# A change to a kernel

A Trainium2 kernel in raw Bass. Each change is traced through the code before it is run; then its result is given, and at the end why.

## The inputs

From the reference program:

~~~python
D_MODEL = 1024
BATCH = 1
SEQ = 256
DEPTH = 2
MLSTM_INNER = 2 * D_MODEL
MLSTM_HEADS = 4
MLSTM_HEAD_DIM = MLSTM_INNER // MLSTM_HEADS
MLSTM_CONV = 4
QKV_BLOCK = 4
MLSTM_CHUNK = 128
S5_GROUP = 16
S5_GROUPS = D_MODEL // S5_GROUP
S5_STATE = 64
S5_CHUNK = 128
DT_MIN = 0.001
DT_MAX = 0.1
D_FF = 2816
N_EXPERTS = 8
TOP_K = 2
N_EVEN = (DEPTH + 1) // 2
N_ODD = DEPTH // 2
DEEPNORM_ALPHA = (2 * DEPTH) ** 0.25
DEEPNORM_BETA = (8 * DEPTH) ** -0.25
LN_EPS = 1e-5
GRID_W = 64
CTX_LEN = 256
N_MIXERS = 3
EPS = 1e-6
ROPE_BASE = 10000.0
Q_BLOCK = 128
N_MOD = 6
MLA_HEADS = 8
MLA_NOPE = 128
MLA_ROPE = 64
MLA_V = 128
MLA_Q_RANK = 384
MLA_KV_RANK = 256
HG_HEADS = 8
HG_DK = D_MODEL // HG_HEADS
HG_DV = D_MODEL // HG_HEADS
HG_CHUNK = 64
DF_HEADS = 8
DF_DQK = D_MODEL // (2 * DF_HEADS)
DF_DV = 2 * DF_DQK
D_FF_2 = -(-(8 * D_MODEL) // (3 * 256)) * 256
N_MLA = (DEPTH + N_MIXERS - 1) // N_MIXERS
N_HG = (DEPTH + N_MIXERS - 2) // N_MIXERS
N_DF = DEPTH // N_MIXERS
def setup_inputs(seed=0):
    out = dict(first_inputs(seed))
    for name, value in second_inputs(seed + 1).items():
        if name != "x":
            out[name + "_2"] = value
    return out
def setup_inputs(seed=0):
    import zlib
    import numpy as np
    out = dict(_drawn_inputs(seed))
    spreads = {}
    factors = {'ada_b': 3.279,
     'ln_mix_g': 2.729,
     'ln_mix_b': 2.83,
     'ln_ffn_g': 2.924,
     'ln_ffn_b': 2.824,
     'mlstm_conv_b': 6.962,
     'mlstm_norm_w': 8.0,
     'mlstm_skip': 8.0,
     's5_lambda_re': 64.0,
     's5_lambda_im': 40.512,
     's5_b_re': 64.0,
     's5_b_im': 64.0,
     's5_c_re': 46.016,
     's5_c_im': 64.0,
     's5_log_dt': 55.424,
     's5_b_glu': 6.132,
     'norm1_w_2': 7.053,
     'norm2_w_2': 6.452,
     'mla_q_norm_w_2': 8.0,
     'mla_kv_norm_w_2': 8.0,
     'mla_qn_w_2': 8.0,
     'mla_qr_w_2': 8.0,
     'mla_kn_w_2': 8.0,
     'mla_kr_w_2': 8.0,
     'hg_o_norm_w_2': 27.082}
    for name, (base, spread) in spreads.items():
        noise = np.random.default_rng([zlib.crc32(name.encode()), seed]).standard_normal(out[name].shape)
        drawn = base * np.exp(spread * noise) if base else spread * noise
        out[name] = jnp.asarray(drawn.astype(out[name].dtype))
    for name, factor in factors.items():
        out[name] = (out[name] * factor).astype(out[name].dtype)
    return out
~~~

## The kernel

This version passes the check below. Parts that the changes do not touch are left out, as marked.

~~~python
from contextlib import ExitStack
import numpy as np
import concourse.bass as bass
from concourse import mybir
P = 128
F32 = mybir.dt.float32
ALU = mybir.AluOpType
ACT = mybir.ActivationFunctionType
AX = mybir.AxisListType
D = 1024
T = 256
DC = D // P
# ... lines 13 to 15 left out
DI = 2 * D
IC = DI // P
NH = 4
DH = DI // NH
HC = DH // P
# ... lines 21 to 34 left out
RING = 6
SLOT = 2048
NB = 4
BANK = 512
LEVELS = [64, 32, 16, 8, 4, 2, 1]
ADA_STAGES = {"a": (0, 6), "b": (6, 18), "c": (24, 24)}
def shape_constants():
    p = np.arange(P)
    parts = {}
    def put(name, a):
        full = np.zeros((P, a.shape[1]), np.float32)
        full[: a.shape[0]] = a
        parts[name] = full
    put("ident", np.eye(P))
    put("ones", np.ones((P, P)))
    put("block4", (p[:, None] // 4 == np.arange(32)[None]).astype(np.float32))
# ... lines 51 to 56 stand in the diff
    rows = T // 64
    row = np.repeat(np.arange(rows, dtype=np.float32), 64)
    col = np.tile(np.arange(64, dtype=np.float32), rows)
    inv = np.power(np.float32(10000.0), -np.arange(0, 32, 2, dtype=np.float32) / np.float32(32)).astype(np.float32)
    ar, ac = row[:, None] * inv, col[:, None] * inv
# ... lines 62 to 75 left out
    masks.append(np.eye(P, dtype=bool))
    put("levels", np.concatenate(masks, 1).astype(np.float32))
    put("earlier", (p[:, None] < p[None]).astype(np.float32))
    put("slots", np.tile(p[None], (P, 1)))
# ... lines 80 to 127 left out
ATTN_SEQ = attention_sequence()
TILES = [("ada_a", 12), ("m_in", 16), ("ada_b", 36), ("m_out", 8), ("ffn0", 3 * FSTEPS), ("ada_c", 48), ("glu", 8),
# ... lines 130 to 137 stand in the diff
        ("moe", 2 * FSTEPS * NE), ("ln3", 2), ("ctxT", 4), ("rms0", 1),
        ("mla_seq", len(MLA_SEQ)), ("rope", AH + 1), ("attn", len(ATTN_SEQ)), ("mla_o", 8), ("rms1", 1),
# ... lines 140 to 142 left out
def build_program(nc, w, const, out):
    _, cols = shape_constants()
    tile_of, job_of = reserve(TILES), reserve(JOBS)
    with ExitStack() as ctx:
        signals = {}
        def S(name):
            if name not in signals:
                signals[name] = ctx.enter_context(nc.semaphore(name))
            return signals[name]
        def sb(name, shape, scope=ctx):
            return scope.enter_context(nc.sbuf_tensor(name, shape, F32))
        loaded = [S(f"slot_loaded{i}") for i in range(RING)]
        tile_begun = S("tile_begun")
        bank_full = [S(f"bank_full{i}") for i in range(NB)]
        bank_out = [S(f"bank_out{i}") for i in range(NB)]
        psum = ctx.enter_context(nc.psum_tensor("psum", [P, 8, BANK], F32))
        ring = sb("ring", [P, RING, SLOT])
        cst = sb("cst", [P, const.shape[1] - 2 * P])
        prow = sb("prow", [P, 5, P])
        par = sb("par", [P, 5 * P])
        xT = sb("xT", [P, DC, T])
# ... lines 164 to 167 left out
        stat = sb("stat", [P, 2, T])
        zeros = sb("zeros", [P, P])
        router_w = sb("router_w", [P, DC, NE])
        one = sb("one", [P, 3])
        ln_eps, rms_eps = one[:, 1:2], one[:, 2:3]
        def c_(name):
            a, b = cols[name]
            return cst[:, a:b]
        ident, ones = c_("ident"), c_("ones")
# ... lines 177 to 180 left out
        def wait_tile(pe, t, it=None, per=0):
            pe.wait_ge(loaded[t % RING], val(16 * (t // RING + 1), it, 16 * (per // RING)))
        def wait_free(pe, j, it=None, per=0):
            if it is not None or j // NB > 0:
                pe.wait_ge(bank_out[j % NB], val(j // NB, it, per // NB))
        def wait_full(eng, j, it=None, per=0):
            eng.wait_ge(bank_full[j % NB], val(j // NB + 1, it, per // NB))
        def full(ins, j):
            ins.then_inc(bank_full[j % NB], 1)
        def out_of(ins, j):
            ins.then_inc(bank_out[j % NB], 1)
        def wait_out(eng, j, it=None, per=0):
            eng.wait_ge(bank_out[j % NB], val(j // NB + 1, it, per // NB))
        def bank(j):
            return psum[:, j % NB, :]
# ... lines 196 to 248 left out
        def col(name, k=0, n=1):
            a = prow_at[name] + k
            return par[:, a:a + n]
        act_in = sb("act_in", [P, DC, T])
        first = ctx.enter_context(ExitStack())
        xm = sb("xm", [P, IC, T + 4], first)
        zs = sb("zs", [P, IC, T], first)
        work = ExitStack()
        xc = sb("xc", [P, IC, T], work)
        qk = sb("qk", [P, IC, 2, T], work)
        vbuf = sb("vbuf", [P, 2, DI], work)
        bd = sb("bd", [P, 3, IC, P], work)
        qkv_small = sb("qkv_small", [P, 3, IC, 4], work)
        wgates = sb("wgates", [P, 3 * IC, 2 * NH], work)
# ... lines 263 to 270 stand in the diff
        nm = bd[:, 0].rearrange("p c o -> p (c o)").rearrange("p (h k t) -> p h k t", h=NH, k=2)
# ... lines 272 to 277 stand in the diff
        hid = zs[:, 0:4].rearrange("p (b a) t -> p b a t", a=2)
        sil = zs[:, 4:8].rearrange("p (b a) t -> p b a t", a=2)
# ... lines 280 to 379 left out
        def _(sp):
            def load(t, width, shape, src, it=None, per=0):
                if it is not None or t >= RING:
                    sp.wait_ge(tile_begun, val(t - RING + 2, it, per))
# ... lines 384 to 386 left out
                sp.dma_start(dst, src).then_inc(loaded[t % RING], 16)
            def load_cols(t, mat, n0, n, k0=0, kc=DC, it=None, per=0):
                src = mat[k0 * P:(k0 + kc) * P].rearrange("(c p) n -> p c n", p=P)[:, :, bass.ds(n0, n)]
                load(t, kc * n, [("p (c n) -> p c n", dict(c=kc))], src, it, per)
# ... lines 391 to 415 left out
            def stage_prep():
                sp.dma_start(cst[:], const[:, 0:cst.shape[1]]).then_inc(S("params_in"), 16)
# ... lines 418 to 421 left out
                for i, name in enumerate(("mlstm_wq", "mlstm_wk", "mlstm_wv")):
                    src = w[name][0].rearrange("(c n) i o -> (n i) c o", n=32)
                    sp.dma_start(qkv_small[:, i], src).then_inc(S("mlstm_small_in"), 16)
                sp.dma_start(wgates[:], w["mlstm_w_gates"][0].rearrange("(c p) g -> p c g", p=P)
                             ).then_inc(S("mlstm_small_in"), 16)
            def stage_ada0():
                ada(tile_of["ada_a"], w["ada_w"][0], 0, 12)
            def stage_mlstm():
                t0 = tile_of["m_in"]
                for j in range(16):
                    load_cols(t0 + j, w["mlstm_w_in"][0], 256 * j, 256)
                ada(tile_of["ada_b"], w["ada_w"][0], 12 * 256, 12)
# ... lines 434 to 440 stand in the diff
            def stage_s5():
                sp.dma_start(order_[:], const[:, cst.shape[1]:].rearrange("p (i s) -> p i s", i=2)
# ... lines 443 to 445 left out
                t0, glu = tile_of["glu"], w["s5_w_glu"][0]
# ... lines 447 to 478 left out
            def stage_ffn2():
                t0 = tile_of["ffn2"]
# ... lines 481 to 485 left out
                for i in range(12):
                    k0 = 4 * (i % 6)
# ... lines 488 to 518 left out
        def _(pe):
            def mm_pair(t, j, src, kc=DC, start=True, stop_=True, it=None, per_t=0, per_j=0, width=256):
# ... lines 521 to 523 left out
                for n in range(2):
                    for k in range(kc):
# ... lines 526 to 528 left out
                        if n == 0 and k == 0:
                            last.then_inc(tile_begun, 1)
                full(last, j)
            def stats(j, src, n, width=T, rows=P):
                wait_free(pe, j)
                for k in range(n):
                    last = pe.matmul(bank(j)[0:rows, 0:width], ones[0:rows, 0:rows], src(k), start=k == 0, stop=k == n - 1)
                full(last, j)
# ... lines 537 to 543 left out
            def ada_columns(stage, s, n):
                pe.wait_ge(S("mod_rows_out"), ADA_STAGES[stage][0] + s + 1)
# ... lines 546 to 551 left out
            def ada_step(stage, s, who, n):
# ... lines 553 to 562 left out
                for k in range(DC):
# ... lines 564 to 567 left out
                    if k in (0, DC - 1):
                        last.then_inc(tile_begun, 1)
# ... lines 570 to 576 left out
            def ffn(name, steps, ready):
                hid = ffn_bufs[name][0]
                t0, j0 = tile_of[name], job_of[name]
# ... lines 580 to 585 left out
                def down(t, i, it, last_step=False):
                    wait_tile(pe, t, it, 6)
                    wait_out(pe, j0 + 2 * i + 1, it, 4)
                    for n in range(DC):
                        for k in range(2):
                            last = pe.matmul(psum[:, NB + n // 2, (n % 2) * T:(n % 2 + 1) * T],
                                             ring[:, t % RING, k * D + n * P:k * D + (n + 1) * P],
                                             hid[:, i % 2, k], start=False, stop=last_step and k == 1,
                                             skip_group_check=True)
                            if n == 0 and k == 0:
                                last.then_inc(tile_begun, 1)
# ... lines 597 to 604 left out
            def stage_prep():
                pe.wait_ge(S("params_in"), 16 * (1 + len(prow_dmas)))
                for g in range(5):
                    turn(job_of["params"] + g, [prow[:, g, :]])
                pe.wait_ge(S("x_in"), 16)
                for g in range(4):
                    turn(job_of["xT"] + g, [xtok[:, a, (2 * g + d) * P:(2 * g + d + 1) * P]
                                            for d in range(2) for a in range(2)])
# ... lines 613 to 624 stand in the diff
                    wait_free(pe, j)
# ... lines 626 to 654 stand in the diff
                wait_free(pe, j)
                pe.wait_ge(S("gate_rows_ready"), 1)
                for a in range(2):
                    last = pe.matmul(bank(j)[:, a * NH:(a + 1) * NH], gate_rows[0:NH, 4, a * P:(a + 1) * P],
                                     ident[0:NH, 0:NH], start=True, stop=True)
                full(last, j)
                for h in range(NH):
                    j = job_of["m_rows"] + h
# ... lines 663 to 676 stand in the diff
                    for s in range(2):
                        for c in range(HC):
# ... lines 679 to 684 stand in the diff
                    wait_out(pe, job_of["m_v"] + 7)
                    for g in range(2):
                        wait_free(pe, j + 2 + g)
                        for e in range(2):
                            for s in range(2):
                                at = h * DH + (2 * g + e) * P
# ... lines 691 to 718 stand in the diff
                layer_norm(1)
            def stage_s5():
# ... lines 721 to 757 left out
            def stage_moe():
# ... lines 759 to 766 left out
                for g in range(4):
                    a, c0 = g // 2, 4 * (g % 2)
# ... lines 769 to 803 left out
                def experts(gathered):
                    t0, j0 = tile_of["moe"], job_of["moe"]
# ... lines 806 to 813 left out
                    def gate_or_up(t, j, u, it):
                        wait_tile(pe, t, it, per_t)
                        wait_free(pe, j, it, per_j)
                        for n in range(2):
                            for k in range(DC):
# ... lines 819 to 823 left out
                                if n == 0 and k == 0:
                                    last.then_inc(tile_begun, 1)
                        full(last, j)
                    def down(t, u, it):
# ... lines 828 to 830 left out
                        for k in range(2):
                            if gathered:
                                for n in range(2):
# ... lines 834 to 837 left out
                                    if n == 0 and k == 0:
                                        last.then_inc(tile_begun, 1)
                            else:
                                for n in range(DC):
# ... lines 842 to 844 left out
                                    if n == 0 and k == 0:
                                        last.then_inc(tile_begun, 1)
# ... lines 847 to 970 left out
            def stage_ffn2():
                rms2(1, [lambda k: rms_sq2[:, k, 0:T], lambda k: rms_sq2[:, k, T:T2]])
                pe.wait_ge(S("a2_ready"), 2)
                t0, j0 = tile_of["ffn2"], job_of["ffn2"]
# ... lines 975 to 988 left out
                for i in range(12):
                    t, k0 = t0 + 22 + i, 4 * (i % 6)
# ... lines 991 to 1004 left out
            def stage_hg():
# ... lines 1006 to 1014 left out
                for i in range(8):
# ... lines 1016 to 1019 left out
                    for a in range(2):
                        tok = (2 * (i % 2) + a) * P
                        for k in range(DC):
                            last = pe.matmul(bank(j)[:, a * T:(a + 1) * T], a2[:, k, tok:tok + P],
                                             ring[:, t % RING, k * 256:(k + 1) * 256], start=k == 0, stop=k == DC - 1)
                            if i % 2 == 0 and a == 0 and k == 0:
                                last.then_inc(tile_begun, 1)
# ... lines 1027 to 1050 left out
                for h in range(AH):
                    for d in range(2):
                        last = pe.matmul(o_at(h), state[:, d, h, T:T + P], ework[:, d, h], start=False, stop=False,
                                         skip_group_check=True)
# ... lines 1055 to 1115 left out
        def _(act):
            def root(j, dst, src, n, eps):
                wait_full(act, j)
                out_of(act.activation(dst, src, ACT.Sqrt, bias=eps[0:dst.shape[0]], scale=1.0 / n), j)
            def layer_norm(i):
                wait_out(act, job_of[f"ln{i}"])
                act.activation(sqr[:], res[:], ACT.Square).then_inc(S("ln_sq_ready"), 1)
                j = job_of[f"ln{i}"] + 1
                root(j, stat[:, 0], bank(j)[:, 0:T], D, ln_eps)
            def mod_rows_out(stage, s):
                act.wait_ge(tile_begun, tile_of[f"ada_{stage}"] + 2 * s + 2)
                act.activation(mod_rows, psum[:, 6, :], ACT.Copy).then_inc(S("mod_rows_out"), 1)
# ... lines 1128 to 1140 left out
            def stage_prep():
                wait_out(act, job_of["params"] + 4)
# ... lines 1143 to 1148 left out
            def stage_mlstm():
# ... lines 1150 to 1157 left out
                for c in range(IC):
                    act.wait_ge(S("conv_sum_ready"), c + 1)
                    act.activation(xc[:, c], xc[:, c], ACT.Silu, bias=col("mlstm_conv_b", c)).then_inc(S("conv_ready"), 1)
                    if c >= 2:
                        j = job_of["m_qk"] + c - 2
                        wait_full(act, j)
                        out_of(act.activation(qk[:, c - 2], bank(j).rearrange("p (a t) -> p a t", a=2), ACT.Copy), j)
                    if c % 2 and c >= 3:
                        mod_rows_out("b", c // 2 - 1)
                for c in range(IC - 2, IC):
                    j = job_of["m_qk"] + c
# ... lines 1169 to 1183 stand in the diff
                act.activation(gate_rows[0:NH, 6], gate_rows[0:NH, 6], ACT.Exp, scale=-1.0).then_inc(S("gate_rows_ready"), 1)
                for h in range(NH):
# ... lines 1186 to 1200 stand in the diff
                act.wait_ge(S("theta_ready"), 1)
                act.activation(sv[:, 3], sv[:, 3], ACT.Exp)
# ... lines 1203 to 1221 left out
            def stage_s5():
# ... lines 1223 to 1227 left out
                for i in range(4):
# ... lines 1229 to 1232 left out
                    for n in range(2):
                        last = act.activation(sil[:, i % 2, n], bank(j)[:, n * T:(n + 1) * T], ACT.Sigmoid,
                                              bias=col("s5_b_glu", DC + 2 * i + n))
                    out_of(last, j)
                layer_norm(2)
            def stage_moe():
# ... lines 1239 to 1254 left out
                def experts(gathered):
                    n_cols = SLOTS if gathered else T
                    def outputs(e, it):
                        act.wait_ge(S("hidden_free"), val(2 + FSTEPS * (e + 1), it, PAIR_STEPS))
                        act.activation(ye[:, 0:BANK], psum[:, NB, :], ACT.Copy)
                        act.activation(ye[:, BANK:D], psum[:, NB + 1, :], ACT.Copy).then_inc(S("ye_ready"), 1)
# ... lines 1261 to 1407 left out
        def _(dve):
# ... lines 1409 to 1413 left out
            def ada(count, l, c0, c1, at, n):
                dve.wait_ge(S("mods_full"), count)
                bias = col(f"ada_b{l}", c0, c1 - c0)[:, :, None].broadcast_to([P, c1 - c0, n])
# ... lines 1417 to 1453 left out
            def ffn_residual(m):
# ... lines 1455 to 1458 left out
                dve.scalar_tensor_tensor(res[:], xT[:], ALPHA, res[:], ALU.mult, ALU.add).then_inc(S("ln_sum_ready"), 1)
            def stage_prep():
# ... lines 1461 to 1466 left out
                for g in range(5):
                    j = job_of["params"] + g
                    wait_full(dve, j)
                    out_of(dve.tensor_copy(par[:, g * P:(g + 1) * P], bank(j)[:, 0:P]), j)
                for g in range(4):
# ... lines 1472 to 1477 stand in the diff
                    for c in range(IC):
# ... lines 1479 to 1484 stand in the diff
                modulate(0, 0, "mlstm_in_ready")
                for c in range(IC):
                    wait_out(dve, job_of["m_in"] + c // 2)
                    dve.tensor_scalar(xc[:, c], xm[:, c, 1:1 + T], col("conv_w", c), None, ALU.mult)
                    for k in range(1, CONV):
                        dve.drain()
# ... lines 1491 to 1507 stand in the diff
                dve.tensor_tensor_scan(g[0:NH, 3], g[0:NH, 7], g[0:NH, 1], 0.0, ALU.mult, ALU.add)
                dve.drain()
                dve.tensor_tensor(g[0:NH, 4], g[0:NH, 0], g[0:NH, 3], ALU.subtract)
                dve.drain()
                dve.tensor_tensor_scan(g[0:NH, 5], g[0:NH, 4], g[0:NH, 4], 0.0, ALU.max, ALU.max)
                dve.drain()
                dve.tensor_tensor(g[0:NH, 6], g[0:NH, 3], g[0:NH, 5], ALU.add)
                dve.tensor_scalar(g[0:NH, 5], g[0:NH, 5], -1.0, None, ALU.mult).then_inc(S("m_sum_ready"), 1)
                j = job_of["m_cT"]
                wait_full(dve, j)
                out_of(dve.tensor_copy(cT, bank(j)[:, 0:2 * NH].rearrange("p (s h) -> p s h", s=2)), j)
                wait_out(dve, job_of["m_qk"] + IC - 1)
                for h in range(NH):
# ... lines 1521 to 1540 stand in the diff
                    out_of(dve.scalar_tensor_tensor(recip_[:, 0], bank(j + 1)[:, 0:T], -1.0, recip_[:, 0],
                                                    ALU.mult, ALU.max), j + 1)
                    dve.drain()
                    dve.reciprocal(recip_[:, 1], recip_[:, 0])
                    dve.drain()
                    for g in range(2):
                        wait_full(dve, j + 2 + g)
# ... lines 1548 to 1574 stand in the diff
                    for n in range(2):
                        last = dve.tensor_scalar(res[:, 2 * g + n], bank(j)[:, n * T:(n + 1) * T],
                                                 mod1[:, 0, 16 + 2 * g + n, 0:1], None, ALU.mult)
                    out_of(last, j)
                dve.drain()
                dve.scalar_tensor_tensor(res[:], xT[:], ALPHA, res[:], ALU.mult, ALU.add).then_inc(S("ln_sum_ready"), 1)
# ... lines 1581 to 1629 left out
            def stage_s5():
# ... lines 1631 to 1643 left out
                def pair(c, i):
# ... lines 1645 to 1647 left out
                    dve.wait_ge(bank_full[j % NB], c + (j // NB + 1))
# ... lines 1649 to 1711 left out
                dve.scalar_tensor_tensor(res[:], xT[:], ALPHA, res[:], ALU.mult, ALU.add).then_inc(S("ln_sum_ready"), 1)
# ... lines 1713 to 1887 left out
            def stage_ffn2():
# ... lines 1889 to 1899 left out
                for half in range(2):
                    dve.wait_ge(S("ffn2_sum"), half + 1)
# ... lines 1902 to 1908 left out
            def stage_hg():
# ... lines 1910 to 1956 left out
                def att_out(n):
# ... lines 1958 to 1964 left out
                    else:
                        mask = c_("levels")[:, (lev - 1) * P:lev * P]
                        ins = dve.tensor_tensor(atts[n % 4], src, mask[:, None, :].broadcast_to([P, 4, P]), ALU.mult)
# ... lines 1968 to 2029 left out
        def _(pool):
            def bc(v, n):
                return v[:, :, None].broadcast_to([P, v.shape[1], n])
# ... lines 2033 to 2038 stand in the diff
            for i in range(2):
                step(bbar[:, i], bmat[:, i], bc(kr, SH), ALU.mult)
                step(btmp, bmat[:, 1 - i], bc(ki, SH), ALU.mult)
# ... lines 2042 to 2111 left out
def kernel(**inputs):
# ... lines 2113 to 2124 left out
    const = nc.dram_tensor("shape_constants", table.shape, F32, kind="ExternalInput").ap()
# ... lines 2126 to 2129 left out
~~~

## The check

Each version is built for the chip and then run in the instruction-level simulator with its race detector on. The run must end, and the outputs must be finite and agree with the reference within bounds. A version can fail by a data race, a semaphore race, a deadlock, NaN or inf, wrong values, a read of memory that it has not written, or a refusal by the build. The simulator fills memory that was never written with NaN and refuses most reads of bytes that still belong to an earlier tile.

## Change 1, to the kernel above

~~~diff
--- before.py
+++ after.py
@@ -51,6 +51,7 @@
     s = p[:, None, None] + P * np.arange(2)[None, :, None]
     put("causal", np.where(s <= np.arange(T)[None, None], 0.0, -1e30).reshape(P, 2 * T))
     put("partial", (p[:, None] % 32 == np.arange(2)[None]).astype(np.float32))
+    put("pick", (p[:, None] % 32 == np.arange(2 * NH)[None]).astype(np.float32))
     put("half", (p[:, None] // 64 == np.arange(2)[None]).astype(np.float32))
     put("parity", ((p[None] // SH) % 2 == p[:, None] // 64).astype(np.float32))
     put("before", np.tile((np.arange(NE)[None] < np.arange(NE)[:, None]).reshape(1, -1), (P, 1)))
@@ -130,8 +131,8 @@
          ("moe", 3 * FSTEPS * NE), ("mla_in", 3), ("mla_uq", 3), ("mla_ukv", 2), ("mla_o", 4),
          ("ffn2", 34), ("hg_z", 8), ("hg_q", 4), ("hg_i", 4), ("hg_g", 4), ("hg_o", 4),
          ("ffn3", 3 * FSTEPS)]
-JOBS = [("params", 5), ("xT", 4), ("m_in", 16), ("m_qk", 16), ("m_vT", 8), ("m_gates", 1),
-        ("m_fsel", 1), ("m_cT", 1), ("m_rows", NH), ("m_v", 8), ("m_head", 4 * NH), ("m_norm", 2 * NH),
+JOBS = [("params", 5), ("xT", 4), ("m_fold", 4), ("m_in", 16), ("m_qk", 16), ("m_fsel", 1),
+        ("m_v", 8), ("m_cT", 1), ("m_rows", NH), ("m_head", 4 * NH),
         ("m_out", 4), ("ln0", 2), ("ffn0", 2 * FSTEPS), ("ln1", 2), ("s_bT", 4), ("s_cT", 4),
         ("s_pair", NPAIR), ("glu", 8), ("ln2", 2), ("router", 1), ("u_tok", 4), ("gateT", 1),
         ("places", 1), ("gates", 4), ("scatterT", 4), ("gather", 16),
@@ -263,8 +264,10 @@
         work.close()
         order_ = sb("order", [P, 2, P], first)
         earlier, slots = order_[:, 0], order_[:, 1]
+        gate_w = wgates[:, 0:2 * IC].rearrange("p (k c) g -> p k c g", k=2)
+        gate_fold = act_in.rearrange("p c t -> p (c t)")[:, 0:12 * IC * NH].rearrange("p (k c g) -> p k c g", k=2, g=2 * NH)
+        lanes = act_in.rearrange("p c t -> p (c t)")[:, 4 * BANK - 4 * P:4 * BANK].rearrange("p (o m) -> p o m", o=4)
         mod_rows = stat.rearrange("p a t -> p (a t)")
-        vT = vbuf.rearrange("p a b -> p (a b)").rearrange("p (c t) -> p c t", t=T)
         xtok = zs.rearrange("p c t -> p (c t)")[:, 0:2 * D].rearrange("p (a d) -> p a d", a=2)
         hT = qk[:, :, 0, :]
         gate_rows = act_in
@@ -272,6 +275,9 @@
         decay = bd[:, 1, 0:4].rearrange("p c o -> p (c o)").rearrange("p (s t) -> p s t", s=2)
         scor = bd[:, 1, 4:12].rearrange("p c o -> p (c o)").rearrange("p (k s t) -> p k s t", k=2, s=2)
         recip_ = bd[:, 1, 12:16].rearrange("p c o -> p (c o)").rearrange("p (k t) -> p k t", k=2)
+        hsq = bd[:, 2, 0:8].rearrange("p c o -> p (c o)").rearrange("p (c t) -> p c t", t=T)
+        h_rstd = bd[:, 2, 8:12].rearrange("p c o -> p (c o)").rearrange("p (k t) -> p k t", k=2)
+        GATES, MEAN, VAR = NB, NB, NB + 1
         cT = small[:, 0:8].rearrange("p (s h) -> p s h", s=2)
         res = xm.rearrange("p c t -> p (c t)")[:, 0:DC * T].rearrange("p (c t) -> p c t", t=T)
         sqr = xm.rearrange("p c t -> p (c t)")[:, DC * T:2 * DC * T].rearrange("p (c t) -> p c t", t=T)
@@ -434,7 +440,7 @@
                 ada(tile_of["ada_b"] + 12, w["ada_w"][1], 0, 24)
                 t0 = tile_of["m_out"]
                 for j in range(8):
-                    load_cols(t0 + j, w["mlstm_w_out"][0], 256 * (j // 2), 256, k0=8 * (j % 2))
+                    load_cols(t0 + j, w["mlstm_w_out"][0], 256 * (j % 4), 256, k0=8 * (j // 4))
             def stage_ffn0():
                 w13 = w["ffn_w13"][0]
                 ffn(tile_of["ffn0"], w13[:, 0:FF], w13[:, FF:2 * FF], w["ffn_w2"][0])
@@ -613,12 +619,24 @@
             def stage_ada0():
                 for i in range(6):
                     ada_step("a", i, 0, 1)
+                    if i == 1:
+                        gate_weights()
                 ada_end("a", 1)
+            def gate_weights():
+                pe.wait_ge(S("lanes_ready"), 1)
+                pe.wait_ge(S("mlstm_small_in"), 64)
+                for o in range(4):
+                    j = job_of["m_fold"] + o
+                    wait_free(pe, j)
+                    full(pe.matmul(bank(j)[:, 0:6 * IC * NH], lanes[:, o], wgates.rearrange("p c g -> p (c g)"),
+                                   start=True, stop=True), j)
             def stage_mlstm():
                 pe.wait_ge(S("mlstm_in_ready"), 1)
                 for j in range(16):
                     mm_pair(tile_of["m_in"] + j, job_of["m_in"] + j, lambda k: act_in[:, k])
                 pe.wait_ge(S("block_diag_ready"), 3)
+                pe.wait_ge(S("gate_fold_ready"), 1)
+                pe.matmul(psum[:, GATES, 0:T], zeros[:], cst[:, 0:T], start=True, stop=False, skip_group_check=True)
                 for c in range(IC):
                     j = job_of["m_qk"] + c
                     pe.wait_ge(S("conv_ready"), c + 1)
@@ -626,29 +644,32 @@
                     for i in range(2):
                         last = pe.matmul(bank(j)[:, i * T:(i + 1) * T], bd[:, i, c], xc[:, c], start=True, stop=True)
                     full(last, j)
+                    if c % 4 == 3:
+                        for src, i in ((xc, 0), (xm, 2)):
+                            for k in range(c - 3, c + 1):
+                                g = 32 * (k % 4)
+                                last = pe.matmul(psum[g:g + 2 * NH, GATES, 0:T], gate_w[:, i // 2, k],
+                                                 src[:, k, 4 * (i // 2):4 * (i // 2) + T],
+                                                 start=False, stop=c == IC - 1 and i == 2, skip_group_check=True)
+                        if c == IC - 1:
+                            last.then_inc(S("gates_full"), 1)
                     if c % 2:
                         ada_step("b", c // 2, 0, 1)
-                for g in range(8):
-                    j = job_of["m_vT"] + g
-                    wait_free(pe, j)
-                    for i in range(2):
-                        last = pe.matmul(bank(j)[:, i * T:(i + 1) * T], bd[:, 2, 2 * g + i], xm[:, 2 * g + i, 4:4 + T],
-                                         start=True, stop=True)
-                    full(last, j)
-                j = job_of["m_gates"]
-                wait_free(pe, j)
-                wait_out(pe, job_of["m_qk"] + IC - 1)
-                wait_out(pe, job_of["m_vT"] + 7)
-                for i in range(3):
-                    for c in range(IC):
-                        src = vT[:, c] if i == 2 else qk[:, c, i]
-                        last = pe.matmul(bank(j)[0:8, 0:T], wgates[:, i * IC + c], src,
-                                         start=i == 0 and c == 0, stop=i == 2 and c == IC - 1)
-                full(last, j)
                 j = job_of["m_fsel"]
                 wait_free(pe, j)
-                wait_out(pe, job_of["m_gates"])
-                full(pe.matmul(bank(j)[0:NH, 0:T], ident[0:8, NH:2 * NH], gate_rows[0:8, 0], start=True, stop=True), j)
+                pe.wait_ge(S("gate_sums_ready"), 1)
+                for i in range(2):
+                    last = pe.matmul(bank(j)[0:NH, i * T:(i + 1) * T], c_("pick")[:, i * NH:(i + 1) * NH], gate_rows[:, 0],
+                                     start=True, stop=True)
+                full(last, j)
+                for g in range(8):
+                    a, c0 = g // 4, 4 * (g % 4)
+                    j = job_of["m_v"] + g
+                    wait_free(pe, j)
+                    for c in range(4):
+                        last = pe.matmul(bank(j)[:, c * P:(c + 1) * P], xm[:, c0 + c, 4 + a * P:4 + (a + 1) * P],
+                                         bd[:, 2, c0 + c], start=True, stop=True)
+                    full(last, j)
                 for i in range(2):
                     ada_step("b", 8 + i, 0, 1)
                 j = job_of["m_cT"]
@@ -663,14 +684,17 @@
                     wait_free(pe, j)
                     full(pe.matmul(bank(j), ident[0:NH, h:h + 1].broadcast_to([NH, P]),
                                    gate_rows[0:NH, 5:7].rearrange("p a t -> p (a t)"), start=True, stop=True), j)
-                for g in range(8):
-                    a, c0 = g // 4, 4 * (g % 4)
-                    j = job_of["m_v"] + g
-                    wait_free(pe, j)
-                    for c in range(4):
-                        last = pe.matmul(bank(j)[:, c * P:(c + 1) * P], xm[:, c0 + c, 4 + a * P:4 + (a + 1) * P],
-                                         bd[:, 2, c0 + c], start=True, stop=True)
-                    full(last, j)
+                def head_mean(h):
+                    wait_out(pe, job_of["m_head"] + 4 * h + 3)
+                    for k in range(HC):
+                        last = pe.matmul(psum[:, MEAN, 0:T], ones, hT[:, h * HC + k], start=k == 0, stop=k == HC - 1)
+                    last.then_inc(S("h_mean_full"), 1)
+                def head_var(h):
+                    pe.wait_ge(S("h_sq_ready"), h + 1)
+                    for k in range(HC):
+                        last = pe.matmul(psum[:, VAR, 0:T], ones, hsq[:, k], start=k == 0, stop=k == HC - 1)
+                    last.then_inc(S("h_var_full"), 1)
+                wait_out(pe, job_of["m_qk"] + IC - 1)
                 for h in range(NH):
                     j = job_of["m_head"] + 4 * h
                     wait_free(pe, j)
@@ -679,6 +703,8 @@
                             last = pe.matmul(bank(j)[:, s * T:(s + 1) * T], qk[:, h * HC + c, 1, s * P:(s + 1) * P],
                                              qk[:, h * HC + c, 0], start=c == 0, stop=c == HC - 1)
                     full(last, j)
+                    if h:
+                        head_mean(h - 1)
                     ada_step("b", 10 + 2 * h, 0, 1)
                     wait_out(pe, j)
                     stats(j + 1, lambda s: scor[:, h % 2, s], 2)
@@ -691,28 +717,30 @@
                                 last = pe.matmul(bank(j + 2 + g)[:, e * T:(e + 1) * T], vbuf[:, s, at:at + P],
                                                  scor[:, h % 2, s], start=s == 0, stop=s == 1)
                         full(last, j + 2 + g)
+                    if h:
+                        head_var(h - 1)
                     ada_step("b", 11 + 2 * h, 0, 1)
                 ada_end("b", 1)
-                for h in range(NH):
-                    j = job_of["m_norm"] + 2 * h
-                    wait_out(pe, job_of["m_head"] + 4 * h + 3)
-                    stats(j, lambda k: hT[:, h * HC + k], HC)
-                    pe.wait_ge(S("h_sq_ready"), h + 1)
-                    stats(j + 1, lambda k: vT[:, (h % 2) * HC + k], HC)
-                pe.wait_ge(S("h_out_ready"), 1)
-                for g in range(4):
-                    t, j = tile_of["m_out"] + 2 * g, job_of["m_out"] + g
-                    wait_tile(pe, t)
-                    wait_tile(pe, t + 1)
-                    wait_free(pe, j)
-                    for n in range(2):
-                        for k in range(IC):
-                            last = pe.matmul(bank(j)[:, n * T:(n + 1) * T],
-                                             ring[:, (t + k // 8) % RING, (k % 8) * 256 + n * P:(k % 8) * 256 + (n + 1) * P],
-                                             hT[:, k], start=k == 0, stop=k == IC - 1)
-                            if (n, k) in ((0, 0), (1, 8)):
-                                last.then_inc(tile_begun, 1)
-                    full(last, j)
+                head_mean(NH - 1)
+                for half in range(2):
+                    pe.wait_ge(S("h_out_ready"), 2 * half + 2)
+                    for g in range(4):
+                        t, j = tile_of["m_out"] + 4 * half + g, job_of["m_out"] + g
+                        wait_tile(pe, t)
+                        if half == 0:
+                            wait_free(pe, j)
+                        for n in range(2):
+                            for k in range(8):
+                                last = pe.matmul(bank(j)[:, n * T:(n + 1) * T],
+                                                 ring[:, t % RING, k * 256 + n * P:k * 256 + (n + 1) * P],
+                                                 hT[:, 8 * half + k], start=half == 0 and n == 0 and k == 0,
+                                                 stop=half == 1 and k == 7, skip_group_check=True)
+                                if n == 0 and k == 0:
+                                    last.then_inc(tile_begun, 1)
+                        if half == 1:
+                            full(last, j)
+                        elif g == 1:
+                            head_var(NH - 1)
                 layer_norm(0)
             def stage_ffn0():
                 ffn("ffn0", FSTEPS, lambda: pe.wait_ge(S("ffn0_in_ready"), 1))
@@ -1169,15 +1197,15 @@
                     wait_full(act, j)
                     out_of(act.activation(qk[:, c], bank(j).rearrange("p (a t) -> p a t", a=2), ACT.Copy), j)
                 mod_rows_out("b", 7)
-                for g in range(8):
-                    j = job_of["m_vT"] + g
-                    wait_full(act, j)
-                    out_of(act.activation(vT[:, 2 * g:2 * g + 2], bank(j).rearrange("p (a t) -> p a t", a=2), ACT.Copy), j)
                 wait_out(act, job_of["m_fsel"])
                 act.activation(gate_rows[0:NH, 2], gate_rows[0:NH, 2], ACT.Exp)
                 act.drain()
                 act.wait_ge(S("eps_ready"), 1)
                 act.activation(gate_rows[0:NH, 2], gate_rows[0:NH, 2], ACT.Ln, bias=one[0:NH, 0:1]).then_inc(S("ln_f_ready"), 1)
+                for g in range(4, 8):
+                    j = job_of["m_v"] + g
+                    wait_full(act, j)
+                    out_of(act.activation(vbuf[:, 1, (g - 4) * BANK:(g - 3) * BANK], bank(j), ACT.Copy), j)
                 for i in range(2):
                     mod_rows_out("b", 8 + i)
                 act.wait_ge(S("m_sum_ready"), 1)
@@ -1186,15 +1214,22 @@
                     for s in range(2):
                         act.wait_ge(S("decay_sum_ready"), 2 * h + s + 1)
                         act.activation(decay[:, s], decay[:, s], ACT.Exp, bias=cT[:, s, h:h + 1]).then_inc(S("decay_ready"), 1)
-                    for i in range(2):
-                        mod_rows_out("b", 10 + 2 * h + i)
-                for h in range(NH):
-                    wait_out(act, job_of["m_norm"] + 2 * h)
-                    act.activation(vT[:, (h % 2) * HC:(h % 2 + 1) * HC], hT[:, h * HC:(h + 1) * HC], ACT.Square
-                                   ).then_inc(S("h_sq_ready"), 1)
-                    j = job_of["m_norm"] + 2 * h + 1
-                    root(j, stat[:, h % 2], bank(j)[:, 0:T], DH, ln_eps)
+                    if h:
+                        head_squares(h - 1)
+                    mod_rows_out("b", 10 + 2 * h)
+                    if h:
+                        head_root(h - 1)
+                    mod_rows_out("b", 11 + 2 * h)
+                head_squares(NH - 1)
+                head_root(NH - 1)
                 layer_norm(0)
+            def head_squares(h):
+                act.wait_ge(S("h_centered"), h + 1)
+                act.activation(hsq, hT[:, h * HC:(h + 1) * HC], ACT.Square).then_inc(S("h_sq_ready"), 1)
+            def head_root(h):
+                act.wait_ge(S("h_var_full"), h + 1)
+                act.activation(h_rstd[:, h % 2], psum[:, VAR, 0:T], ACT.Sqrt, bias=ln_eps, scale=1.0 / DH
+                               ).then_inc(S("h_root_ready"), 1)
             def s5_exponentials():
                 act.wait_ge(S("s5_in"), 9 * 16)
                 act.activation(sv[:, 0], sv[:, 0], ACT.Exp).then_inc(S("dt_ready"), 1)
@@ -1472,6 +1507,10 @@
                     j = job_of["xT"] + g
                     wait_full(dve, j)
                     out_of(dve.tensor_copy(xT[:, 2 * g:2 * g + 2], bank(j).rearrange("p (a t) -> p a t", a=2)), j)
+                for o in range(4):
+                    last = dve.tensor_copy(lanes[:, o].rearrange("p (n i) -> p n i", i=4),
+                                           ident.rearrange("p (n o) -> p n o", o=4)[:, :, o:o + 1].broadcast_to([P, 32, 4]))
+                last.then_inc(S("lanes_ready"), 1)
                 dve.wait_ge(S("mlstm_small_in"), 64)
                 mask = c_("block4")[:, :, None].broadcast_to([P, 32, 4])
                 for i in range(3):
@@ -1479,6 +1518,19 @@
                         last = dve.tensor_tensor(bd[:, i, c].rearrange("p (n o) -> p n o", o=4),
                                                  qkv_small[:, i, c:c + 1].broadcast_to([P, 32, 4]), mask, ALU.mult)
                     last.then_inc(S("block_diag_ready"), 1)
+                qkv = qkv_small.rearrange("p i c o -> p (i c) o")
+                for o in range(4):
+                    j = job_of["m_fold"] + o
+                    wait_full(dve, j)
+                    out_of(dve.tensor_tensor(gate_fold[:, min(o, 1)],
+                                             bank(j)[:, 0:6 * IC * NH].rearrange("p (c g) -> p c g", g=2 * NH),
+                                             qkv[:, :, o:o + 1].broadcast_to([P, 3 * IC, 2 * NH]), ALU.mult), j)
+                    dve.drain()
+                    if o:
+                        dve.tensor_tensor(gate_fold[:, 0], gate_fold[:, 0], gate_fold[:, 1], ALU.add)
+                        dve.drain()
+                dve.tensor_tensor(gate_w[:, 0], gate_fold[:, 0, 0:IC], gate_fold[:, 0, IC:2 * IC], ALU.add)
+                dve.tensor_copy(gate_w[:, 1], gate_fold[:, 0, 2 * IC:3 * IC]).then_inc(S("gate_fold_ready"), 1)
             def stage_ada0():
                 ada(1, 0, 0, 24, 0, 1)
             def stage_mlstm():
@@ -1491,17 +1543,22 @@
                         last = dve.scalar_tensor_tensor(xc[:, c], xm[:, c, 1 + k:1 + k + T], col("conv_w", k * IC + c),
                                                         xc[:, c], ALU.mult, ALU.add)
                     last.then_inc(S("conv_sum_ready"), 1)
-                j = job_of["m_gates"]
-                wait_full(dve, j)
+                dve.wait_ge(S("gates_full"), 1)
                 g = gate_rows
-                out_of(dve.tensor_scalar(g[0:8, 0], bank(j)[0:8, 0:T], col("b_gates")[0:8], None, ALU.add), j)
+                dve.tensor_scalar(g[:, 0], psum[:, GATES, 0:T], col("b_gates"), None, ALU.add
+                                  ).then_inc(S("gate_sums_ready"), 1)
                 j = job_of["m_fsel"]
                 wait_full(dve, j)
-                f = bank(j)[0:NH, 0:T]
+                f = bank(j)[0:NH, T:2 * T]
+                dve.tensor_copy(g[0:NH, 0], bank(j)[0:NH, 0:T])
                 dve.tensor_scalar(g[0:NH, 1], f, 0.0, None, ALU.min)
                 dve.drain()
                 out_of(dve.scalar_tensor_tensor(g[0:NH, 2], g[0:NH, 1], 2.0, f, ALU.mult, ALU.subtract), j)
                 dve.memset(g[0:NH, 7], 1.0)
+                for v in range(4):
+                    j = job_of["m_v"] + v
+                    wait_full(dve, j)
+                    out_of(dve.tensor_copy(vbuf[:, 0, v * BANK:(v + 1) * BANK], bank(j)), j)
                 dve.wait_ge(S("ln_f_ready"), 1)
                 dve.tensor_tensor(g[0:NH, 1], g[0:NH, 1], g[0:NH, 2], ALU.subtract)
                 dve.drain()
@@ -1521,20 +1578,34 @@
                     j = job_of["m_rows"] + h
                     wait_full(dve, j)
                     out_of(dve.tensor_copy(nm[:, h], bank(j).rearrange("p (k t) -> p k t", k=2)), j)
-                for g in range(8):
-                    a, c0 = g // 4, 4 * (g % 4)
-                    j = job_of["m_v"] + g
-                    wait_full(dve, j)
-                    out_of(dve.tensor_copy(vbuf[:, a, c0 * P:(c0 + 4) * P], bank(j)), j)
                 causal = c_("causal").rearrange("p (s t) -> p s t", s=2)
-                for h in range(NH):
+                def decays(h):
                     for s in range(2):
                         dve.tensor_tensor(decay[:, s], nm[:, h, 0], causal[:, s], ALU.add).then_inc(S("decay_sum_ready"), 1)
+                def head_centre(h):
+                    dve.wait_ge(S("h_mean_full"), h + 1)
+                    hh = hT[:, h * HC:(h + 1) * HC]
+                    dve.scalar_tensor_tensor(hh, psum[:, MEAN:MEAN + 1, 0:T].broadcast_to([P, HC, T]), -1.0 / DH, hh,
+                                             ALU.mult, ALU.add).then_inc(S("h_centered"), 1)
+                def head_scale(h):
+                    hh, rstd = hT[:, h * HC:(h + 1) * HC], h_rstd[:, h % 2:h % 2 + 1]
+                    dve.wait_ge(S("h_root_ready"), h + 1)
+                    dve.reciprocal(rstd, rstd)
+                    dve.drain()
+                    dve.tensor_tensor(hh, hh, rstd.broadcast_to([P, HC, T]), ALU.mult)
+                    dve.wait_ge(S("skip_ready"), h + 1)
+                    dve.drain()
+                    dve.tensor_tensor(hh, hh, zs[:, h * HC:(h + 1) * HC], ALU.mult).then_inc(S("h_scaled"), 1)
+                dve.drain()
+                decays(0)
+                for h in range(NH):
                     j = job_of["m_head"] + 4 * h
                     dve.wait_ge(S("decay_ready"), 2 * h + 2)
                     wait_full(dve, j)
                     out_of(dve.scalar_tensor_tensor(scor[:, h % 2], bank(j).rearrange("p (s t) -> p s t", s=2), DH ** -0.5,
                                                   decay[:], ALU.mult, ALU.mult), j)
+                    if h:
+                        head_centre(h - 1)
                     wait_full(dve, j + 1)
                     dve.tensor_tensor(recip_[:, 0], bank(j + 1)[:, 0:T], nm[:, h, 1], ALU.max)
                     dve.drain()
@@ -1548,27 +1619,14 @@
                         out_of(dve.tensor_tensor(hT[:, h * HC + 2 * g:h * HC + 2 * g + 2],
                                                bank(j + 2 + g).rearrange("p (a t) -> p a t", a=2),
                                                recip_[:, 1:2].broadcast_to([P, 2, T]), ALU.mult), j + 2 + g)
+                    if h + 1 < NH:
+                        decays(h + 1)
+                    if h:
+                        head_scale(h - 1)
+                head_centre(NH - 1)
                 ada(2, 0, 24, 48, 24, 1)
                 ada(2, 1, 0, 48, 48, 1)
-                for h in range(NH):
-                    j = job_of["m_norm"] + 2 * h
-                    wait_full(dve, j)
-                    hh = hT[:, h * HC:(h + 1) * HC]
-                    out_of(dve.scalar_tensor_tensor(hh, bank(j)[:, None, 0:T].broadcast_to([P, HC, T]), -1.0 / DH, hh,
-                                                  ALU.mult, ALU.add), j)
-                    wait_out(dve, j + 1)
-                    dve.reciprocal(stat[:, h % 2], stat[:, h % 2])
-                    dve.drain()
-                    dve.tensor_tensor(hh, hh, stat[:, h % 2:h % 2 + 1].broadcast_to([P, HC, T]), ALU.mult)
-                    dve.drain()
-                    for c in range(h * HC, (h + 1) * HC):
-                        dve.tensor_scalar(xc[:, c], xc[:, c], col("mlstm_skip", c), None, ALU.mult)
-                    dve.drain()
-                    for c in range(h * HC, (h + 1) * HC):
-                        dve.scalar_tensor_tensor(hT[:, c], hT[:, c], col("mlstm_norm_w", c), xc[:, c], ALU.mult, ALU.add)
-                    dve.drain()
-                    last = dve.tensor_tensor(hh, hh, zs[:, h * HC:(h + 1) * HC], ALU.mult)
-                last.then_inc(S("h_out_ready"), 1)
+                head_scale(NH - 1)
                 for g in range(4):
                     j = job_of["m_out"] + g
                     wait_full(dve, j)
@@ -2033,6 +2091,21 @@
             def step(*a):
                 pool.tensor_tensor(*a)
                 pool.drain()
+            pool.wait_ge(S("gates_full"), 1)
+            for h in range(NH):
+                for c in range(h * HC, (h + 1) * HC):
+                    pool.tensor_scalar(xc[:, c], xc[:, c], col("mlstm_skip", c), None, ALU.mult)
+                pool.drain()
+                hc = slice(h * HC, (h + 1) * HC)
+                pool.tensor_tensor(xc[:, hc], xc[:, hc], zs[:, hc], ALU.mult)
+                pool.drain()
+                for c in range(h * HC, (h + 1) * HC):
+                    last = pool.tensor_scalar(zs[:, c], zs[:, c], col("mlstm_norm_w", c), None, ALU.mult)
+                last.then_inc(S("skip_ready"), 1)
+            for h in range(NH):
+                hc = slice(h * HC, (h + 1) * HC)
+                pool.wait_ge(S("h_scaled"), h + 1)
+                pool.tensor_tensor(hT[:, hc], hT[:, hc], xc[:, hc], ALU.add).then_inc(S("h_out_ready"), 1)
             sn, kr, ki, cs = (sv[:, i] for i in (5, 10, 11, 12))
             pool.wait_ge(S("s5_params_ready"), 1)
             pool.wait_ge(S("s5_in"), 9 * 16)
~~~

### Trace

1. Inventory in diff order.
- New constant `pick` [P,8], placed before `earlier` and `slots`.
- `JOBS` drops `m_vT`, `m_gates` and `m_norm`, gains `m_fold` and moves `m_v`.
- Views: `gate_w` on wgates; `gate_fold` and `lanes` on act_in; `hsq` and `h_rstd` on `bd[:, 2]`; GATES and MEAN are bank 4, VAR is bank 5.
- SP: `m_out` tiles go by K half.
- PE: `gate_weights`, gate accumulation, `m_fsel` by `pick`, early `m_v`, head mean and variance inside the head loop, `m_out` in two halves.
- ACT: takes half of `m_v`; squares and root move into the head loop.
- DVE: lanes, fold, gate sums, centre and scale split.
- Pool: the skip term and the final add.

2. Job numbers: params 0–4, xT 5–8, m_fold 9–12, m_in 13–28, m_qk 29–44, m_fsel 45, m_v 46–53, m_cT 54, m_rows 55–58, m_head 59–74, m_out 75–78, ln0 79–80. Does PE issue in this order? `gate_weights` runs in ada0 before m_in. Then come m_qk, m_fsel, m_v, m_cT, m_rows, m_head and m_out. It does. Job 9 is bank 1 and needs count 2, from jobs 1 and 5.

3. Fold arithmetic. `lanes[p,o,4n+i]` is 1 where p=4n+o, so row 4n+i of the product is wgates[4n+o], over 6*16*4=384 columns. DVE multiplies by `qkv_small[4n+i, :, o]` and sums over o. That equals W·wgates on the input row. `gate_fold` is 768 wide, which is 2 x 48 x 8, and sits in columns 0–767; lanes are in 1536–2047, so they are disjoint. Drains separate product and sum. `gate_w` overwrites wgates only after DVE has waited for all four fold banks, so PE's reads are over. Q and K weights are added since both act on xc.

4. Could the fold wait block? DVE signals `lanes_ready` before waiting on m_fold. PE reaches it after ada steps 0 and 1, fed by SP and ACT. The wait of 64 is four DMAs of 16. `modulate` overwrites act_in later on DVE, behind those bank waits. No cycle shows.

5. GATES. `zeros` times cst with `start=True` writes bank 4 over 128 partitions and 256 columns, giving zeros with bits set. The later matmuls write 8 rows at partitions 0, 32, 64 and 96 with `start=False`, so they add; the Trainium skill's PSUM page gives that rule per quadrant and column. At c=3 chunks 0–3 are read, at c=15 chunks 12–15, and `conv_ready` c+1 covers xc. The convolution has read xm, so xm is ready too. xm starts at 4 as the V product does. The writer of `zeros` is in left-out lines.

6. `gate_rows[:, 0]` takes 128 partitions plus `col("b_gates")`. Would bias at partitions 32, 64 or 96 be counted? Only if the padding of that parameter row is nonzero; its fill is left out. It is likely not NaN. A zero fill is consistent with the printed code, though not proved. `pick` sums p%32 = 0..3 to the input gates and 4..7 to the forget gates, matching `f` at T:2T. DVE rewrites g[0:NH,0] only after m_fsel is full, so PE has read it.

7. m_v: DVE empties 46–49 and ACT 50–53. PE's `wait_out(m_v + 7)` names only ACT's last job. Are DVE's copies covered? Jobs 50–53 reuse the four banks of 46–49, and `wait_free` on each made PE wait for them. Covered.

8. Head loop reuse. `head_mean(h)` rewrites bank 4 after waiting for head h's last evacuation; DVE issued `head_centre(h-1)` before that evacuation. `head_var(h)` waits for `h_sq_ready` h+1, which ACT gives after `head_root(h-1)`. hsq is overwritten after ACT has waited for the previous `h_var_full`. `h_rstd` for head 2 reuses head 0's slot; ACT waits for `h_centered` 3, which follows `head_scale(0)` on DVE. bd[:,2] was last read in m_v, whose banks ACT awaited. All these overwrites are ordered.

9. Cycle check at h=3. ACT applies exp to the decays that DVE issued at the end of h=2. DVE takes scores, then `head_centre(2)` on PE's mean. ACT squares, empties ada step 16, and waits for `h_var_full` 3. PE issues step 16, denominators, values, `head_var(2)`, then step 17. DVE ends with `head_scale(2)`. Afterwards PE ends ada and issues `head_mean(3)`; half 0 needs only `h_out_ready` 2 and at g=1 issues `head_var(3)`, which lets head 3 finish before half 1 needs 4. It makes progress.

10. m_out accumulation. Each of four banks opens with `start=True` at n=0,k=0; n=1 finds clear bits and overwrites, then half 1 adds. No other job uses those banks between halves, as MEAN and VAR live in 4 and 5. Tiles 0–3 are K chunks 0–7 and tiles 4–7 chunks 8–15, each raising `tile_begun` once, as SP expects.

11. Pool. The result is hn*(zs*norm_w) + xc*skip*zs, equal to the old product. xc is rewritten after `gates_full`, which follows every PE read of xc. Drains separate xc and zs steps. DVE waits for `skip_ready` h+1 before using zs, and Pool for `h_scaled` h+1 before touching hT. All operands are SBUF, which Pool may access. Is zs written before Pool reads it? Its evacuation is among left-out ACT lines ahead of the conv loop; ACT's order and `conv_ready` 16 then cover it, if ACT writes it.

12. Does order_ over the closed xc space clash with Pool's late reads? SP gets there after ffn0's tile loads, which need PE past `h_out_ready` 4. Closed. DVE's same-engine reads: `dve.drain()` precedes `decays(0)`; `head_scale` drains between its three operations; `head_centre` reads hT across a semaphore trip.

13. Stat: mod_rows aliases it while ada interleaves with the norms, and the root now goes to `h_rstd`, so the old sharing is avoided. Growth is 32 bytes per partition.

14. No fault is found in printed lines. The riskiest access is Pool's rewrite of xc and zs beside the head loop, closed by `pool.wait_ge(S("gates_full"), 1)` and `dve.wait_ge(S("skip_ready"), h + 1)`. What remains open is the bias padding and the unseen setup of `zeros` and zs. The forecast is a pass.

Verdict before the run: it passes the check (chance of passing: 83 in 100).

### Result

The version passed the check. It also gave the right result on a Trainium2 chip.

## Why change 1 passed

A near version failed with a data race:

~~~text
RaceCondition: Single-core race (core 0)
READ(bd) without proper synchronization with prior op WRITE(bd) which is DVE instruction #167, but this READ is only synchronized with DVE instructions through #166.
Prior Instruction I-9849 : DVE TensorCopy wait:S[bank_full3]>=14 out=[dt.float32@bd_set:[[6144, 128], [1, 512]]] in=[dt.float32@psum_set+1536:[[4096, 128], [1, 512]]]  update:S[bank_out3]++1
Current Instruction I-9856 : DVE TensorTensor out=[dt.float32@bd_set+2048:[[6144, 128], [1, 256]]] in=[dt.float32@bd_set:[[6144, 128], [1, 256]], dt.float32@cst_set+288:[[2604, 128], [1, 256]]] op=AluOpType.add  update:S[decay_sum_ready]++1
~~~

From that version to this one:

~~~diff
--- before.py
+++ after.py
@@ -1597,4 +1597,5 @@
                     dve.drain()
                     dve.tensor_tensor(hh, hh, zs[:, h * HC:(h + 1) * HC], ALU.mult).then_inc(S("h_scaled"), 1)
+                dve.drain()
                 decays(0)
                 for h in range(NH):
~~~

The easiest place to break is the start of the head loop. DVE copies four row sets with `dve.tensor_copy(nm[:, h], ...)`. `decays(0)` then reads `nm[:, 0, 0]`. Both are on DVE, and the added `dve.drain()` before `decays(0)` orders them.

The near version differs only by that line, and its message names the pair. The earlier instruction is I-9849, a TensorCopy waiting on `S[bank_full3]>=14`. Job 55 (`m_rows`, h = 0) is bank 3 and waits for 55//4 + 1 = 14. It writes 512 columns of `bd` from 0. I-9856 reads the first 256 of them, adds `causal`, and writes at 2048, which is `decay[:, 0]`. The write I-9849 is DVE #167, while the read in I-9856 is synchronized only through #166.

In the kernel before the change, the eight `m_v` copies stood between. Their banks were reused after `m_rows`, so each `wait_full` came from a matmul behind `wait_free`, and that behind the row copies. Moving `m_v` ahead of `m_rows` removed this semaphore trip.

The rule that queue order alone does not order a write and a later read on DVE comes from the message. The Trainium skill's VectorE page also says a same-engine read-after-write needs protection. It measured one intervening DVE op as enough. Three further row copies stand between here, so harm on a chip from the near version is unclear and not run.

The trace in hindsight. Step 12 holds the deciding fact: "`dve.drain()` precedes `decays(0)`". It gives this one clause and does not say that the move of `m_v` took away the earlier order. Step 14 instead names Pool's rewrite of `xc` and `zs` as the riskiest access, so the outcome was reached with the true weak point only touched. Steps 5, 6 and 11 rested on left-out lines: the writer of `zeros`, the padding of the `b_gates` row and the evacuation into `zs`. The simulator pass and the right result on a chip settle these for the inputs used. The cycle doubts of steps 4 and 9 are settled too, since the run ended.

To carry over. When a block of bank evacuations is moved out from between a DVE write and a later DVE read, check whether its waits carried the order between them, and look for a drain or semaphore that replaces it.
